# A change to a kernel

A Trainium2 kernel in Tile. Each change is traced through the code before it is run; then its result is given, and at the end why.

## The inputs

From the reference program:

~~~python
D_MODEL = 1024
BATCH = 1
SEQ = 256
DEPTH = 1
CHUNK = 64
N_META = 16
BLOCK = math.gcd(N_META, CHUNK)
N_MIXERS = 2
N_LAYERS_A = (DEPTH + N_MIXERS - 1) // N_MIXERS
N_LAYERS_B = DEPTH // N_MIXERS
EPS = 1e-6
D_FF = 2816
A_HEADS = 8
A_DK = D_MODEL // 2 // A_HEADS
A_DV = D_MODEL // A_HEADS
A_CONV = 4
A_QK = A_HEADS * A_DK
A_V = A_HEADS * A_DV
A_COLS = 2 * A_QK + 2 * A_V + 2 * A_HEADS
B_HEADS = 8
B_DK = 128
B_DV = D_MODEL // B_HEADS
B_F = B_HEADS * B_DK
B_I = B_HEADS * B_DV
B_COLS = 2 * B_F + 2 * B_I
DEPTH_2 = 2
N_A_LAYERS = DEPTH_2 // 2
N_B_LAYERS = DEPTH_2 - N_A_LAYERS
NEG_INF = -1e30
GDN_QK_HEADS = 8
GDN_V_HEADS = 16
GDN_HEAD_DIM = 128
GDN_QK_DIM = GDN_QK_HEADS * GDN_HEAD_DIM
GDN_V_DIM = GDN_V_HEADS * GDN_HEAD_DIM
GDN_CONV_DIM = 2 * GDN_QK_DIM + GDN_V_DIM
GDN_IN_DIM = GDN_CONV_DIM + GDN_V_DIM + 2 * GDN_V_HEADS
GDN_CONV_WIDTH = 4
GDN_CHUNK = 64
SWA_Q_HEADS = 16
SWA_KV_HEADS = 4
SWA_GROUP = SWA_Q_HEADS // SWA_KV_HEADS
SWA_WINDOW = 128
def setup_inputs(seed=0):
    out = dict(first_inputs(seed))
    for name, value in second_inputs(seed + 1).items():
        if name != "x":
            out[name + "_2"] = value
    return out
def setup_inputs(seed=0):
    import zlib
    import numpy as np
    out = dict(_drawn_inputs(seed))
    spreads = {}
    factors = {'a_conv_b': 3.451,
     'a_norm_w_2': 4.205,
     'a_out_norm_w_2': 6.774,
     'kv_norm_w_2': 8.0,
     'b_norm_w_2': 8.0,
     'b_sinks_2': 197.091,
     'ffn_norm_w_2': 4.184,
     'ffn_conv_b_2': 4.063,
     'final_norm_w_2': 22.533,
     'rel_bias_table_2': 3.201}
    for name, (base, spread) in spreads.items():
        noise = np.random.default_rng([zlib.crc32(name.encode()), seed]).standard_normal(out[name].shape)
        drawn = base * np.exp(spread * noise) if base else spread * noise
        out[name] = jnp.asarray(drawn.astype(out[name].dtype))
    for name, factor in factors.items():
        out[name] = (out[name] * factor).astype(out[name].dtype)
    return out
~~~

## The kernel

This version passes the check below. Parts that the changes do not touch are left out, as marked.

~~~python
import math
from contextlib import ExitStack, contextmanager
import numpy as np
import concourse.bass as bass
import concourse.tile as tile
from concourse import mybir
from concourse._compat import with_exitstack
F32 = mybir.dt.float32
F32R = mybir.dt.float32r
I32 = mybir.dt.int32
AF = mybir.ActivationFunctionType
ALU = mybir.AluOpType
AX = mybir.AxisListType
PSUM = bass.MemoryType.PSUM
DRAM = bass.MemoryType.DRAM
D = 1024
KD = 8
NM = 16
SEQ = 256
TT = NM + SEQ
KF = 22
EPS = 1e-6
NEG = -1e30
G_COL = 0
AC_W = 96
AC_B = AC_W + 32
GC_W = AC_B + 8
FC_W = GC_W + 128
FC_B = FC_W + 2 * 132
# ... lines 30 to 38 stand in the diff
NKC = 512
class Weave:
    def __init__(self, pe, dve):
        self.pe, self.fill_dve = pe, dve
        self.now = self.dve = self.block = self.pool = 0.0
        self.done, self.fillers, self.chains, self.active, self.delayed = set(), [], [], [], []
        self.free = [0.0] * 8
    def mark(self, *name):
        self.done.add(name)
    def work(self, d, after=0.0):
        self.dve = max(self.dve, self.now + after) + d
        return self.dve
    def later(self, gen, t):
        self.delayed.append([t, gen])
    def gate(self, depth):
        while self.now < self.free[-depth]:
            yield self.free[-depth]
    def step(self):
        while self.fillers:
            try:
                r = next(self.fillers[0])
            except StopIteration:
                self.fillers.pop(0)
                return True
            self.block = 1e9
            if r is None:
                self.now += self.pe
                self.work(self.fill_dve)
                return True
            if isinstance(r, float):
# ... lines 69 to 72 left out
    def advance(self, c, pool):
        try:
            cost, lat, d = next(c[1])
            self.now += cost
            c[0] = (self.work(d) if d else self.now) + lat
        except StopIteration:
            pool.remove(c)
    def need(self, name):
        while name not in self.done:
            ready = [c for c in self.delayed if c[0] <= self.now]
            if ready:
                self.advance(ready[0], self.delayed)
            elif not self.step():
                self.now = min([c[0] for c in self.delayed] + [self.block])
    def run(self, conc):
        while self.chains or self.active or self.delayed or self.fillers:
            for c in list(self.chains):
                if len(self.active) < conc and all(d in self.done for d in c[0]):
                    self.active.append([self.now, c[1]])
                    self.chains.remove(c)
            pick = None
            for pool in (self.delayed, self.active):
                for c in pool:
                    if pick is None and c[0] <= self.now:
                        pick = (c, pool)
            if pick is not None:
                self.advance(*pick)
            elif not self.step():
                self.now = min([c[0] for c in self.delayed + self.active] + [self.block])
@with_exitstack
def stack_kernel(ctx, tc, w, xt, cols, rows, gw, baw, rel, kc, kb, out):
    nc = tc.nc
    V, S, P_, T_ = nc.vector, nc.scalar, nc.gpsimd, nc.tensor
    const = ctx.enter_context(tc.tile_pool(name="const", bufs=1))
    wraw = ctx.enter_context(tc.tile_pool(name="wraw", bufs=4))
    wspl = ctx.enter_context(tc.tile_pool(name="wspl", bufs=5))
    act_p = ctx.enter_context(tc.tile_pool(name="act", bufs=1))
    wk = ctx.enter_context(tc.tile_pool(name="wk", bufs=2))
    sm = ctx.enter_context(tc.tile_pool(name="sm", bufs=2))
    pp = ctx.enter_context(tc.tile_pool(name="pp", bufs=1, space=PSUM))
    rot = [0]
    def ps_mm(tag=None):
        if tag is None:
            rot[0] += 1
            tag = "st" if rot[0] % 3 == 0 else "mm"
        return pp.tile([128, 512], F32, name=tag, tag=tag, bufs=2 if tag == "st" else 4)
    def ps_ax():
        return pp.tile([128, 512], F32, name="ax", tag="ax", bufs=2)
    def after(first, then):
# ... lines 122 to 127 stand in the diff
    whole = {}
    def in_extra(u):
        return state["extra"] is not None and u < state["end"] and u % 8 in (1, 4, 7)
    def load_half(u, raw=None):
        if raw is None:
            raw = whole.get(u)
            if raw is None:
                raw = wraw.tile([128, 1024], F32, name="raw", tag="raw")
            lastw[0] = nc.sync.dma_start(out=raw, in_=w[u // 2, :, (u % 2) * 1024:(u % 2) * 1024 + 1024])
        if u in whole:
            state["half"][u] = (raw, None, None)
            return
        pool = state["extra"] if in_extra(u) else wspl
        hi = pool.tile([128, 1024], F32R, name="whi", tag="whi")
        lo = pool.tile([128, 1024], F32R, name="wlo", tag="wlo")
        for c in ((0, 512), (512, 1024)):
            S.copy(hi[:, c[0]:c[1]], raw[:, c[0]:c[1]])
        for c in ((0, 512), (512, 1024)) if u == 0 else ((0, 1024),):
            V.tensor_tensor(out=lo[:, c[0]:c[1]], in0=raw[:, c[0]:c[1]], in1=hi[:, c[0]:c[1]].bitcast(F32),
                            op=ALU.subtract)
        state["half"][u] = (hi, lo, pool)
    @contextmanager
    def more_weights(first, tiles):
        with tc.tile_pool(name="wx", bufs=3) as pool:
            state["extra"], state["end"] = pool, (first + tiles) // 8
            yield
            state["extra"] = None
    def ahead(cur, want):
        while state["next"] < NH and state["next"] <= want:
            u = state["next"]
            extra = in_extra(u)
            live = [v for v in range(cur, u) if state["half"][v][2] is (state["extra"] if extra else wspl)]
# ... lines 160 to 163 left out
    def wtile(base, i):
        t = base + i
        hf = t // 8
        u = hf
# ... lines 168 to 171 left out
        ahead(hf, u)
        hi, lo, _ = state["half"][hf]
        c = (t % 8) * 128
        return hi[:, c:c + 128], None if lo is None else lo[:, c:c + 128]
# ... lines 176 to 188 left out
    for u in range(1, 4):
        raws.append(wraw.tile([128, 1024], F32, name="raw", tag="raw"))
# ... lines 191 to 211 left out
    def mm3(ps, wt, x, first, last):
        hi, lo = wt
        xhh, xll = x
        T_.matmul(ps, hi, xhh, start=first, stop=False)
        T_.matmul(ps, hi, xll, start=False, stop=False)
        lastmm[0] = T_.matmul(ps, lo, xhh, start=False, stop=last)
# ... lines 218 to 222 left out
    def proj(base, nm, kt, rhs, T, evac, group=0, mid=None, pss=None):
        m = 0
        if group:
# ... lines 226 to 235 left out
            if mid is not None:
# ... lines 237 to 255 left out
    def warm(ps, n, dep=None):
        for _ in range(n):
            ins = T_.matmul(ps[:, 0:128], ones, ones, start=True, stop=True)
            if dep is not None:
                after(dep, ins)
    class Norm:
# ... lines 262 to 266 left out
        def add(self, src, warm=True):
            a = self.acc[:, :self.T]
            if self.pe is not None:
# ... lines 270 to 277 left out
            else:
# ... lines 279 to 282 left out
                else:
                    self.last = sq
# ... lines 285 to 288 left out
        def finish(self, half=False, act=True, fill=(0, 0)):
# ... lines 290 to 296 left out
            if pa is None:
                pa = ps_ax()
                for src in (self.acc, self.last):
                    for i, o in enumerate(offs):
                        ins = T_.matmul(pa[:, i:i + 1], src[:, o:o + 128], ones[:, 0:1],
                                        start=src is self.acc and i == 0, stop=src is self.last and i == n - 1)
                if fill[0]:
                    warm(pw, fill[0], ins)
# ... lines 305 to 314 left out
            for i, o in enumerate(offs):
                wd = NM if (T == TT and i == 0) else 128
                ins = T_.transpose(pb[:, o:o + wd], rt[:wd, i:i + 1].to_broadcast([wd, 128]), ident[:wd, :wd])
            if fill[1]:
                warm(pw, fill[1], ins)
# ... lines 320 to 344 left out
    def down(base, kt, rhs, T, t0, post, fin, group=0, pss=None):
        if post is None:
# ... lines 347 to 365 left out
    def ffn(base, T, t0, rb, conv, post, fin, group=4, gi=None):
        with tc.tile_pool(name="hid", bufs=1) as hp, more_weights(base, 66 * KD):
# ... lines 368 to 370 left out
            def evac(m, ps):
# ... lines 372 to 375 left out
                if conv is None:
# ... lines 377 to 397 left out
            proj(base, 2 * KF, KD, xrhs(t0), T, evac, group=group, mid=None if gi is None else lambda: rescale(gi, t0, rb))
# ... lines 399 to 411 left out
    nc.gpsimd.dma_start(out=rowt, in_=bass.AP(tensor=rows.tensor, offset=rows.offset, ap=[[0, 128], [1, 64]]))
# ... lines 413 to 425 left out
    def lnsig(x, n, pool, dep=None):
# ... lines 427 to 429 left out
        ins = S.activation(out=e, in_=a, func=AF.Exp, scale=-1.0)
        if dep is not None:
            after(dep, ins)
# ... lines 433 to 448 left out
    with tc.tile_pool(name="ml", bufs=1) as mp, tc.tile_pool(name="mw", bufs=2) as mq, more_weights(base, 32 * KD):
# ... lines 450 to 545 left out
        def exp_after(ins):
            after(lastsilu[0], ins)
# ... lines 548 to 617 left out
            if i % 2 == 0:
                ogp(4 + i // 2)
                if i < 6:
                    sc(i // 2 + 1)
            if i:
                fin_head(i - 1)
        fin_head(7)
        base += 24 * KD
        down(base, 8, lambda k: (hh[:, k, :], hl[:, k, :]), SEQ, NM, (3, False), fin, group=4)
        base += 8 * KD
    _, rb = n2.finish()
    gdr = ctx.enter_context(tc.tile_pool(name="gdr", bufs=1, space=DRAM))
    UG = 4 * 129 * 32
    ud = [gdr.tile([16, UG], F32, name=f"ud{i}") for i in range(2)]
    xyd = [gdr.tile([64, 32, 64], F32, name=f"xyd{i}") for i in range(2)]
    n3 = []
    gv = ctx.enter_context(ExitStack())
    gvp = gv.enter_context(tc.tile_pool(name="gv", bufs=1))
    gx_ = gvp.tile([128, 4096], F32, name="gx", tag="Vn")
    xg = gx_[:, 0:2048].rearrange("p (k t) -> p k t", k=KD)
    u0 = base // 8 + 66
    whole.update({u0: gx_[:, 2048:3072], u0 + 1: gx_[:, 3072:4096], u0 + 2: None, u0 + 3: None})
    def fin(m):
        S.activation(out=xg[:, m, :], in_=h[:, m, NM:], func=AF.Identity, scale=gcol(6, m))
        if m == 0:
            n3.append(Norm(SEQ, True))
        n3[0].add(h[:, m, NM:])
    ffn(base, SEQ, NM, rb, None, (5, True), fin)
    base += 66 * KD
    _, rb = n3[0].finish()
# ... lines 648 to 656 stand in the diff
        pss = ps_mm("mm")
        qT, kT = {}, {}
        def conv4(c, ps, scaled=True):
            if not scaled:
                zr = wk.tile([128, TT], F32, name="zr", tag="sq", bufs=3)[:, :SEQ]
                V.tensor_tensor(out=zr, in0=ps, in1=rb[:, :SEQ], op=ALU.mult)
                ps = zr
            wc = lambda tap: colt[:, GC_W + tap * 32 + c:GC_W + tap * 32 + c + 1]
            y = wk.tile([128, TT], F32, name="gy", tag="fu0", bufs=3)[:, :SEQ]
            S.activation(out=y, in_=ps, func=AF.Copy, scale=wc(3))
            for d in (1, 2, 3):
                V.scalar_tensor_tensor(out=y[:, d:], in0=ps[:, :SEQ - d], scalar=wc(3 - d), in1=y[:, d:],
# ... lines 669 to 675 stand in the diff
                return ps_mm()
            nfill[0] += 1
            return ps_mm("st") if nfill[0] % 3 else ps_ax()
        tanh0 = [None]
        def tanh_silu(dst, y):
            t = wk.tile([128, TT], F32, name="vs", tag="fu1", bufs=2)[:, :SEQ]
            tanh0[0] = S.activation(out=t, in_=y, func=AF.Tanh, scale=0.5)
            V.scalar_tensor_tensor(out=dst, in0=t, scalar=1.0, in1=y, op0=ALU.add, op1=ALU.mult)
        def ev_qk(m, ps):
            y = conv4((m + 8) % 16, ps, m >= 4)
# ... lines 686 to 694 stand in the diff
            yield 0.0, 1.0, 0.0
            for i in range(2):
                T_.matmul(pss[:, i * 16 + m:i * 16 + m + 1], sq[:, i * 128:i * 128 + 128], ones[:, 0:1],
                          start=True, stop=True)
            fill.mark("q", m)
            yield 0.43, 0.0, 0.0
        def qkp(m):
            late = ("g",) in fill.done
            yield from fill.gate(3)
            ps = ps_fill(late)[:, :SEQ]
            b0 = base + pos["kq"[m // 8], m % 8] * KD
            for k in range(KD):
                mm3(ps, wtile(b0, k), xrhs(NM)(k), k == 0, k == KD - 1)
                yield
            ev_qk(m, ps)
        def vp(m):
            late = ("g",) in fill.done
            yield from fill.gate(3)
            ps = ps_fill(late)[:, :SEQ]
            b0 = base + pos["v", m] * KD
            for k in range(KD):
                mm3(ps, wtile(b0, k), xrhs(NM)(k), k == 0, k == KD - 1)
# ... lines 717 to 725 stand in the diff
            pt = ps_ax()
            for i in range(2):
                T_.transpose(pt[:, i * 128:i * 128 + 128], y[:, i * 128:i * 128 + 128], ident)
            for i in range(2):
                S.activation(out=Vn[:, i, m, :], in_=pt[:, i * 128:i * 128 + 128], func=AF.Copy,
                             scale=nkh[:, i, m // 2:m // 2 + 1])
            fill.mark("v", m)
            yield 0.43, 0.0, 0.0
        bar = gp.tile([32, SEQ], F32, name="bar")
        bab = gp.tile([128, 2, 32], F32, name="bab")
        def first():
            pss4 = [ps_mm()[:, :SEQ] for _ in range(4)]
            for k in range(KD):
                for j in range(4):
                    t = 4 * k + j
                    T_.matmul(pss4[j], wtile(base, t)[0], xg[:, k, :], start=k == 0, stop=k == KD - 1)
            psb = ps_ax()
            for k in range(KD):
                T_.matmul(psb[:32, :SEQ], bat[:, 32 * k:32 * k + 32], xg[:, k, :], start=k == 0, stop=k == KD - 1)
            V.tensor_tensor(out=bar, in0=psb[:32, :SEQ], in1=rb[:32, :SEQ], op=ALU.mult)
            rescale(6, NM, rb)
            for j in range(4):
                ev_qk(j, pss4[j])
        def gates():
            yield 0.0, 0.8, 0.0
            pbt = ps_ax()
            for i in range(2):
                T_.transpose(pbt[:, i * 32:i * 32 + 32], bar[:, i * 128:i * 128 + 128], ident[:32, :32])
            V.tensor_copy(bab, pbt[:, 0:64].rearrange("p (a b) -> p a b", a=2))
            yield 0.2, 0.3, 0.2
            fill.mark("b")
        ssk = gp.tile([128, 2, 8], F32, name="ssk")
        nq2 = gp.tile([128, 2, 8], F32, name="nq2")
        nk = gp.tile([128, 2, 8], F32, name="nk")
        nkh = gp.tile([128, 2, 8], F32, name="nkh")
        rk2 = gp.tile([128, 2, 8], F32, name="rk2")
        ax_ = gp.tile([128, 2, 16], F32, name="ax_")
        ea = gp.tile([128, 16], F32, name="ea")
        gg = gp.tile([128, 2, 16], F32, name="gg")
        bt = gp.tile([128, 2, 16], F32, name="bt")
        cc = gp.tile([128, 2, 16], F32, name="cc")
        cn = gp.tile([128, 2, 16], F32, name="cn")
        gc = gp.tile([128, 2, 16], F32, name="gc")
        gx = gp.tile([128, 16], F32, name="gx")
        def norms():
            psv = pss[:, 0:32].rearrange("p (a b) -> p a b", a=2)
            V.tensor_scalar(out=ssk, in0=psv[:, :, 0:8], scalar1=4.0 * EPS, scalar2=None, op0=ALU.add)
            sskf = ssk.rearrange("p a b -> p (a b)")
            rk = rsqrt_dve(sskf, 16, gp)
            V.tensor_tensor(out=nk.rearrange("p a b -> p (a b)"), in0=sskf, in1=rk, op=ALU.mult)
            V.tensor_scalar(out=nkh, in0=nk, scalar1=0.5, scalar2=None, op0=ALU.mult)
            V.reciprocal(rk2.rearrange("p a b -> p (a b)"), sskf)
            fill.mark("n")
            yield 0.0, 0.0, 2.4
        def norms_q():
            psv = pss[:, 0:32].rearrange("p (a b) -> p a b", a=2)
            V.tensor_scalar(out=nq2, in0=psv[:, :, 8:16], scalar1=4.0 * EPS, scalar2=4.0 * 128.0 * EPS,
                            op0=ALU.add, op1=ALU.mult)
            yield 0.0, 0.0, 0.1
            fill.mark("nq")
        def gates2():
            V.tensor_tensor(out=ax_, in0=bab[:, :, 16:32],
                            in1=rowt[:, 16:32].unsqueeze(1).to_broadcast([128, 2, 16]), op=ALU.add)
            axf = ax_.rearrange("p a b -> p (a b)")
            lg = lnsig(axf, 32, gp)
            V.tensor_scalar(out=axf, in0=axf, scalar1=0.0, scalar2=None, op0=ALU.max)
            V.scalar_tensor_tensor(out=axf, in0=lg, scalar=2.0, in1=axf, op0=ALU.mult, op1=ALU.add)
            after(tanh0[0], S.activation(out=ea, in_=rowt[:, 32:48], func=AF.Exp))
            V.scalar_tensor_tensor(out=gg, in0=ax_, scalar=-1.0, in1=ea.unsqueeze(1).to_broadcast([128, 2, 16]),
                                   op0=ALU.mult, op1=ALU.mult)
            S.activation(out=bt, in_=bab[:, :, 0:16], func=AF.Exp, scale=-1.0)
            btf = bt.rearrange("p a b -> p (a b)")
            V.tensor_scalar(out=btf, in0=btf, scalar1=1.0, scalar2=None, op0=ALU.add)
            V.reciprocal(btf, btf)
            for i in range(2):
                V.tensor_tensor(out=cc[:, i, :].rearrange("p (a b) -> p a b", b=2),
# ... lines 802 to 808 stand in the diff
            T_.matmul(pgc[:, 32:48], ones, gg[:, 0, :], start=True, stop=True)
            V.tensor_copy(gc, pgc[:, 0:32].rearrange("p (a b) -> p a b", a=2))
            V.tensor_tensor(out=gx, in0=pgc[:, 32:48], in1=gc[:, 0, :], op=ALU.subtract)
            yield 0.3, 0.3, 0.2
            fill.mark("g")
        N21, A, zs, hhs, hls = {}, {}, {}, {}, {}
        def urows(g):
            t = ud[g // 16]
            return bass.AP(tensor=t.tensor, offset=t.offset + (g % 16) * UG, ap=[[128, 128], [UG, 2], [1, 128]])
        def zp(m):
            yield from fill.gate(3)
            ps = ps_fill(True)[:, :SEQ]
            b0 = base + pos["z", m] * KD
            for k in range(KD):
                mm3(ps, wtile(b0, k), xrhs(NM)(k), k == 0, k == KD - 1)
                yield
            t = wk.tile([128, TT], F32, name="zt", tag="fu1", bufs=2)[:, :SEQ]
            S.activation(out=t, in_=ps, func=AF.Tanh, scale=0.5)
# ... lines 827 to 833 stand in the diff
            pk = ps_mm("mm")
            T_.matmul(pk[:, 0:256], kt[:, 0:128], kt, start=True, stop=True)
            T_.matmul(pk[:, 256:384], kt[:, 128:256], kt[:, 128:256], start=True, stop=True)
            pq = ps_mm("mm")
            T_.matmul(pq[:, 0:256], kt[:, 0:128], qt, start=True, stop=True)
            T_.matmul(pq[:, 256:384], kt[:, 128:256], qt[:, 128:256], start=True, stop=True)
            pqm = gq.tile([128, 2, 128], F32, name="pqm", tag="pqm", bufs=1)
            V.tensor_tensor(out=pqm, in0=pq[:, 0:384].rearrange("p (a b) -> p a b", a=3)[:, 0:3:2, :],
                            in1=tri.unsqueeze(1).to_broadcast([128, 2, 128]), op=ALU.mult)
            U, A[q8], N21[q8] = [unit(), unit()], [unit(), unit(), unit()], unit()
            pgs = ps_mm("mm")
            for j in range(2):
                vh = 2 * q8 + j
                pg = pgs[:, j * 256:j * 256 + 256]
                for i in range(2):
                    T_.transpose(pg[:, i * 128:i * 128 + 128], gc[:, i, vh:vh + 1].to_broadcast([128, 128]), ident)
                dc = gq.tile([128, 384], F32, name="dc", tag="dc", bufs=2)
                for i in range(2):
                    S.activation(out=dc[:, i * 256:i * 256 + 128], in_=pg[:, i * 128:i * 128 + 128], func=AF.Relu,
                                 scale=-1.0, bias=gc[:, i, vh:vh + 1])
                S.activation(out=dc[:, 128:256], in_=pg[:, 128:256], func=AF.Exp, bias=gx[:, vh:vh + 1])
                dv = dc.rearrange("p (a b) -> p a b", a=3)[:, 0:3:2, :]
                S.activation(out=dv, in_=dv, func=AF.Exp, scale=-1.0)
                for i in range(2):
                    V.scalar_tensor_tensor(out=U[j][:, i * 128:i * 128 + 128], in0=pk[:, i * 256:i * 256 + 128],
                                           scalar=cn[:, i, vh:vh + 1], in1=dc[:, i * 256:i * 256 + 128],
                                           op0=ALU.mult, op1=ALU.mult)
                t = fill.work(0.8)
                fill.later(ustore(q8, j, U[j]), t + 0.5)
                V.tensor_tensor(out=N21[q8][:, j * 128:j * 128 + 128], in0=pk[:, 128:256], in1=dc[:, 128:256],
                                op=ALU.mult)
# ... lines 865 to 876 stand in the diff
        def front(hf):
            for q8 in range(4 * hf, 4 * hf + 4):
                while ("q", 8 + q8) not in fill.done:
                    yield 0.0, 0.5, 0.0
                yield from stage1(q8)
            fill.mark("f", hf)
        B = gp.tile([128, 32, 32], F32, name="B", tag="B")
        Z = gp.tile([128, 32, 32, 2], F32, name="Z", tag="Z")
        P_.memset(Z, 0.0)
        P_.memset(Z.rearrange("p a b t -> p (a b t)")[:, 0:2048:66], 1.0)
        tmp = gp.tile([128, 256], F32, name="tmp")
        lastinv = [None]
# ... lines 889 to 900 stand in the diff
                t = tmp[pr, 0:n * (i + 1)].rearrange("p (r j) -> p r j", r=n)
                ins = P_.tensor_tensor(out=t, in0=X[:, i, 0:i + 1].unsqueeze(1).to_broadcast([64, n, i + 1]),
                                 in1=B[pr, i, i + 1:32].unsqueeze(2).to_broadcast([64, n, i + 1]), op=ALU.mult)
                if first is None and lastinv[0] is not None:
                    after(lastinv[0], ins)
                first = ins
# ... lines 907 to 914 stand in the diff
            u = [unit(), unit()]
            for j in range(2):
                nc.sync.dma_start(out=u[j], in_=urows(4 * q8 + 2 * j))
            t = max(fill.now, turn[0])
            turn[0] = t + 5.0
            yield 0.0, t - fill.now, 0.0
            if q8 < 6:
                XY = xyt[q8 % 3]
            elif q8 == 6:
                XY = gp.tile([128, 4, 256], F32, name="XY", tag="B")
                P_.memset(XY, 0.0)
            else:
                XY = gp.tile([128, 2048], F32, name="XY", tag="Z")[:, 0:1024].rearrange("p (g c) -> p g c", g=4)
# ... lines 928 to 937 stand in the diff
            def us(g, r0, nr, c0, ncl):
                return u[g // 2][r0:r0 + nr, (g % 2) * 128 + c0:(g % 2) * 128 + c0 + ncl]
            r32 = unit()[:, 0:128].rearrange("p (g n) -> p g n", g=4)
            pr = ps_mm("mm")
            for b in (0, 64):
                for g in range(4):
                    ins = T_.matmul(pr[b + 32:b + 64, g * 32:g * 32 + 32], us(g, b, 32, b + 32, 32), X[b:b + 32, g, b:b + 32],
                                    start=True, stop=True)
                    if b == 0 and g == 0:
                        after(lastmm[0], ins)
            for b in (32, 96):
                S.copy(r32[b:b + 32], pr[b:b + 32, 0:128].rearrange("p (g n) -> p g n", g=4))
            yield 0.5, 0.9, 0.0
            px = ps_mm("mm")
            for b in (0, 64):
                for g in range(4):
                    T_.matmul(px[b:b + 32, g * 32:g * 32 + 32], r32[b + 32:b + 64, g, :],
                              Y[b + 32:b + 64, g, b + 32:b + 64], start=True, stop=True)
                for g in range(4 if b == 0 else 0):
                    T_.matmul(px[b + 32:b + 64, g * 32:g * 32 + 32], Y[b + 32:b + 64, g, b + 32:b + 64],
                              r32[b + 32:b + 64, g, :], start=True, stop=True)
            for b in (0, 64):
# ... lines 960 to 966 stand in the diff
                T_.matmul(pr[64:128, g * 64:g * 64 + 64], us(g, 0, 64, 64, 64), X[0:64, g, 0:64], start=True, stop=True)
            S.copy(r64[64:128], pr[64:128, 0:256].rearrange("p (g n) -> p g n", g=4))
            yield 0.43, 0.7, 0.0
            px = ps_mm("mm")
# ... lines 971 to 977 stand in the diff
            pcs = [unit(), unit()]
            pc = [pcs[g // 2][:, (g % 2) * 128:(g % 2) * 128 + 128] for g in range(4)]
            fill.need(("v", 2 * q8))
            fill.need(("v", 2 * q8 + 1))
            pw = ps_mm("mm")
            for j in range(2):
                vh = 2 * q8 + j
                T_.matmul(pw[:, j * 128:j * 128 + 128], Y[:, 2 * j], Vn[:, 0, vh, :], start=True, stop=True)
                S.activation(out=pc[2 * j], in_=pw[:, j * 128:j * 128 + 128], func=AF.Copy,
                             scale=cc[:, 0, vh:vh + 1])
            yield 0.43, 1.0, 0.0
            pw2 = ps_mm("mm")
            for j in range(2):
                T_.matmul(pw2[:, j * 128:j * 128 + 128], n21[:, j * 128:j * 128 + 128], pc[2 * j],
# ... lines 992 to 998 stand in the diff
                T_.matmul(pw3[:, j * 128:j * 128 + 128], Y[:, 2 * j + 1], Vn[:, 1, vh, :], start=True, stop=True)
                S.activation(out=pc[2 * j + 1], in_=pw3[:, j * 128:j * 128 + 128], func=AF.Copy,
                             scale=cc[:, 1, vh:vh + 1])
            yield 0.43, 1.0, 0.0
            yield from outp(q8, pc)
        def outp(q8, pc):
            aa = A.pop(q8)
            po = ps_mm("mm")
            ss = sm.tile([128, 4], F32, name="ss", tag="ss")
            for j in range(2):
                o0 = j * 256
                T_.matmul(po[:, o0:o0 + 128], aa[j][:, 0:128], pc[2 * j], start=True, stop=True)
                T_.matmul(po[:, o0 + 128:o0 + 256], aa[2][:, j * 128:j * 128 + 128], pc[2 * j], start=True, stop=False)
                T_.matmul(po[:, o0 + 128:o0 + 256], aa[j][:, 128:256], pc[2 * j + 1],
                          start=False, stop=True)
            obs = [unit(), unit()]
            ob = [obs[g // 2][:, (g % 2) * 128:(g % 2) * 128 + 128] for g in range(4)]
            for g in range(4):
                S.activation(out=ob[g], in_=po[:, g * 128:g * 128 + 128], func=AF.Square,
                             accum_out=ss[:, g:g + 1])
            rv = sm.tile([128, 4], F32, name="rv", tag="rv")
            V.scalar_tensor_tensor(out=rv.rearrange("p (j i) -> p j i", j=2),
                                   in0=ss.rearrange("p (j i) -> p j i", j=2), scalar=4.0 / 128.0,
                                   in1=nq2[:, :, q8].unsqueeze(1).to_broadcast([128, 2, 2]),
                                   op0=ALU.mult, op1=ALU.add)
# ... lines 1024 to 1030 stand in the diff
            for j in range(2):
                vh = 2 * q8 + j
                fill.need(("z", vh))
                y = gq.tile([128, 256], F32, name="gyo", tag="gyo", bufs=1)
                V.scalar_tensor_tensor(out=y, in0=pt[:, j * 256:j * 256 + 256], scalar=colt[:, WO_C:WO_C + 1],
# ... lines 1036 to 1042 stand in the diff
            while any(("v", m) not in fill.done for m in range(16)):
                yield ("v",)
            acc = [ps_mm("st"), ps_mm("st"), ps_ax(), ps_ax()]
            pss = [acc[j // 2][:, (j % 2) * SEQ:(j % 2) * SEQ + SEQ] for j in range(KD)]
            for k in range(16):
                while ("h", k // 2) not in fill.done:
                    yield ("h", k // 2)
                for j in range(KD):
                    mm3(pss[j], wtile(base_o, KD * k + j), (hhs[k], hls[k]), k == 0 and j % 2 == 0, k == 15 and j % 2 == 1)
                    yield
            for j in range(KD):
                ev_o(j, pss[j])
        def ev_o(m, ps):
# ... lines 1056 to 1061 stand in the diff
        fill.chains = [([("q", 4)], gates()), ([("q", m) for m in range(8)], norms()),
                       ([("q", m) for m in range(8, 16)], norms_q()), ([("n",), ("b",)], gates2()),
                       ([("g",)], front(0)), ([("s", 0)], invert(0)), ([("f", 0)], front(1)),
                       ([("s", 1), ("s", 0)], invert(1))]
        for q8 in range(8):
            cond = [("i", q8 // 4)]
            if 3 <= q8 < 6:
# ... lines 1069 to 1074 stand in the diff
    n5 = Norm(SEQ)
    def fin(m):
        prep(m, 7, NM)
        n5.add(h[:, m, NM:])
    bctx = ctx.enter_context(ExitStack())
    bp = bctx.enter_context(tc.tile_pool(name="bias", bufs=1))
    relt = bp.tile([32, 16], F32, name="relt")
    kbt = bp.tile([33, 384], F32, name="kbt")
    msk = bp.tile([16, 384], F32, name="msk")
    bv = bp.tile([16, 384], F32, name="bv")
    Tb = bp.tile([128, 16, 256], F32, name="Tb")
    bvd = gdr.tile([16, 16, 384], F32, name="bvd")
    def bias_in():
        nc.gpsimd.dma_start(out=relt, in_=rel)
        nc.gpsimd.dma_start(out=kbt, in_=kb)
        nc.gpsimd.dma_start(out=msk, in_=bass.AP(tensor=kb.tensor, offset=kb.offset + 32 * 384, ap=[[0, 16], [1, 384]]))
    def bias_rows():
        pb = ps_ax()
        T_.matmul(pb[:16, 0:384], relt, kbt[:32, :], start=True, stop=True)
        V.tensor_tensor(out=bv, in0=pb[:16, 0:384], in1=msk, op=ALU.add)
        nc.gpsimd.dma_start(out=bvd.rearrange("q h x -> h q x"), in_=bv.unsqueeze(1).to_broadcast([16, 16, 384]))
    pace = bp.tile([128, 16], F32, name="pace")
    def bias_tile(a):
        P_.tensor_copy(pace[:, a:a + 1], newest[0].bitcast(F32))
        nc.gpsimd.dma_start(out=Tb[8 * a:8 * a + 8], in_=bass.AP(
            tensor=bvd.tensor, offset=bvd.offset + (a % 2) * 8 * (16 * 384 - 1) + 127 - 16 * (a // 2), ap=[[16 * 384 - 1, 8], [384, 16], [1, 256]]))
    background[:] = [bias_in, lambda: None, bias_rows, lambda: None]
    for a in range(16):
        background += [lambda a=a: bias_tile(a)]
    ffn(base, SEQ, NM, rb, 0, None, fin, gi=9)
# ... lines 1105 to 1110 left out
    with more_weights(base, 20 * KD), tc.tile_pool(name="at", bufs=1) as ap_, tc.tile_pool(name="aw", bufs=2) as aq:
        kk = ap_.tile([128, 2, SEQ], F32, name="kk")
        vt = ap_.tile([128, 2, 256], F32, name="vt")
        hh = ap_.tile([128, 8, SEQ], F32R, name="ahh")
        hl = ap_.tile([128, 8, SEQ], F32R, name="ahl")
        def ev_kv(m, ps):
            if m < 2:
                V.tensor_tensor(out=kk[:, m, :], in0=ps, in1=rb[:, :SEQ], op=ALU.mult)
            else:
# ... lines 1120 to 1124 left out
                for i in range(2):
                    S.activation(out=vt[:, i, (m - 2) * 128:(m - 2) * 128 + 128], in_=pt[:, i * 128:i * 128 + 128],
                                 func=AF.Copy, scale=rt[:, i:i + 1])
        proj(base, 4, KD, xrhs(NM), SEQ, ev_kv, group=4)
# ... lines 1129 to 1137 left out
        def hq_of(m, hf):
            return (m if m < 4 else m + 4) + 4 * hf
        def sco(m):
# ... lines 1141 to 1144 left out
            for c0, c1, i, n in ((0, 128, 0, 128), (128, 384, 1, 256)):
                for hf in range(2):
                    pr = slice(64 * hf, 64 * hf + 64)
                    T_.matmul(pq[hf][:, c0:c1], qt[pr, 128 * i:128 * i + 128], kk[pr, (h0 + 4 * hf) // 8, 0:n],
                              start=True, stop=True)
            for hf in range(2):
                hq, ps_ = h0 + 4 * hf, pq[hf]
# ... lines 1152 to 1156 left out
                V.reduce_max(out=mx[:, hf, 0:1], in_=s[:, 0:128], axis=AX.X)
                V.reduce_max(out=mx[:, hf, 1:2], in_=s[:, 128:384], axis=AX.X)
                ss.append(s)
# ... lines 1160 to 1162 left out
            for hf in range(2):
                hq = h0 + 4 * hf
                sk = rowt[:, 48 + hq:49 + hq]
                s = ss[hf]
                V.tensor_scalar(out=nm[:, hf, :], in0=mx[:, hf, :], scalar1=sk, scalar2=-1.0,
                                op0=ALU.max, op1=ALU.mult)
                S.activation(out=s[:, 0:128], in_=s[:, 0:128], func=AF.Exp, bias=nm[:, hf, 0:1],
                             accum_out=dn[:, hf, 0:1])
                S.activation(out=s[:, 128:384], in_=s[:, 128:384], func=AF.Exp, bias=nm[:, hf, 1:2],
                             accum_out=dn[:, hf, 1:2])
                S.activation(out=es[:, hf, :], in_=nm[:, hf, :], func=AF.Exp, bias=sk)
# ... lines 1174 to 1176 left out
        def pv(m):
            ss, dn = pts.pop(m)
            pTs = []
            for hf in range(2):
                pt = ps_ax()
                for i in range(3):
                    T_.transpose(pt[:, i * 128:i * 128 + 128], ss[hf][:, i * 128:i * 128 + 128], ident)
                pT = aq.tile([128, 384], F32, name="pT", tag="pT", bufs=3)
                S.copy(pT, pt[:, 0:384])
                pTs.append(pT)
            po = ps_mm("mm" if m >= 6 else None)
            for hf in range(2):
                kv = hq_of(m, hf) // 4
                v0 = vt[:, 0, kv * 64:kv * 64 + 64]
                v1 = vt[:, 1, kv * 64:kv * 64 + 64]
                pT = pTs[hf]
                o0 = hf * 64
# ... lines 1194 to 1249 left out
def layout(inputs):
# ... lines 1251 to 1263 left out
    parts += [_tiles(gi[:, :6144], [dict(k=8, q=0, v=16, z=32)[kind] + m for kind, m in GD_ORDER], 4),
# ... lines 1265 to 1304 left out
def kernel(**inputs):
# ... lines 1306 to 1310 left out
    for n, a in arrs.items():
        arrays[f"in_{n}"] = a
        args[n] = nc.dram_tensor(f"in_{n}", a.shape, mybir.dt.from_np(a.dtype), kind="ExternalInput").ap()
    out = nc.dram_tensor("out_t", (128, 8, SEQ), F32, kind="ExternalOutput").ap()
# ... lines 1315 to 1320 left out
~~~

## The check

Each version is built for the chip and then run in the instruction-level simulator with its race detector on. The run must end, and the outputs must be finite and agree with the reference within bounds. A version can fail by a data race, a semaphore race, a deadlock, NaN or inf, wrong values, a read of memory that it has not written, or a refusal by the build. The simulator fills memory that was never written with NaN and refuses most reads of bytes that still belong to an earlier tile. Tile gives a tile its slot at its first write; tiles of one tag take their slots in the order in which the code first writes them, while other ready work may be reordered; a deadlock over slots is found when the kernel is built.

## Change 1, to the kernel above

~~~diff
--- before.py
+++ after.py
@@ -30,9 +30,9 @@
 WO_C = FC_B + 88
 NCOL = WO_C + 1
 LOOK = 3
-INVERT_COST = 55.0
-GD_ORDER = [(kind, m) for kind, a, b in (("k", 0, 8), ("q", 0, 4), ("z", 0, 8), ("q", 4, 8), ("z", 8, 16), ("v", 0, 16))
-            for m in range(a, b)]
+INVERT_COST = 51.0
+GD_ORDER = [(kind, m) for kind, a, b in (("k", 0, 8), ("q", 0, 4), ("z", 0, 8), ("q", 4, 8)) for m in range(a, b)]
+GD_ORDER += [km for m in range(8) for km in (("v", m), ("z", 8 + m))] + [("v", m) for m in range(8, 16)]
 K_ID = 0
 K_TRI = 128
 K_ML = 256
@@ -122,6 +122,17 @@
         tc.add_manual_dep(then.ins, first.ins.name,
                           mybir.DependencyInfo(mybir.DependencyClass.NoSync, mybir.DependencyReason.DATA),
                           reason="order")
+    class InOrder:
+        last = None
+        def keep(self, ins):
+            if self.last is not None:
+                after(self.last, ins)
+            self.last = ins
+            return ins
+        def matmul(self, *a, **k):
+            return self.keep(nc.tensor.matmul(*a, **k))
+        def transpose(self, *a, **k):
+            return self.keep(nc.tensor.transpose(*a, **k))
     lastw, lastmm = [None], [None]
     state = {"next": 0, "half": {}, "extra": None, "end": 0}
     NH = 2 * w.shape[0]
@@ -648,9 +659,9 @@
     n4 = Norm(SEQ)
     with tc.tile_pool(name="gd", bufs=1) as gp, tc.tile_pool(name="gw", bufs=2) as gq:
         def unit():
-            return gp.tile([128, SEQ], F32, name="u1k", tag="u1k", bufs=55)
+            return gp.tile([128, SEQ], F32, name="u1k", tag="u1k", bufs=56)
         def unit_r():
-            return gp.tile([128, SEQ], F32R, name="u1k", tag="u1k", bufs=55)
+            return gp.tile([128, SEQ], F32R, name="u1k", tag="u1k", bufs=56)
         Vn = gvp.tile([128, 2, 16, 128], F32, name="Vn", tag="Vn")
         bat = unit()
         nc.gpsimd.dma_start(out=bat, in_=baw.rearrange("p a b -> p (a b)"))
@@ -669,7 +680,7 @@
                                        op0=ALU.mult, op1=ALU.add)
             return y
         pos = {km: i for i, km in enumerate(GD_ORDER)}
-        fill = Weave(pe=0.32, dve=0.14)
+        fill = Weave(pe=0.355, dve=0.155)
         nfill = [0]
         def ps_fill(late):
             if not late:
@@ -686,9 +697,9 @@
             dst = unit()
             (kT if m < 8 else qT)[m % 8] = dst
             tanh_silu(dst, y)
-            t = fill.work(1.2 if m >= 4 else 1.55)
+            t = fill.work(1.43 if m >= 4 else 1.85)
             fill.free.append(t)
-            fill.later(sumsq(m, dst), fill.work(0.34, t + 0.6 - fill.now) + 0.3)
+            fill.later(sumsq(m, dst), fill.work(0.47, t + 0.6 - fill.now) + 0.3)
         def sumsq(m, src):
             sq = wk.tile([128, TT], F32, name="sq", tag="sq", bufs=3)
             S.activation(out=sq[:, :SEQ], in_=src, func=AF.Square)
@@ -717,9 +728,9 @@
                 yield
             y = conv4(16 + m, ps)
             tanh_silu(y, y)
-            t = fill.work(1.2)
+            t = fill.work(1.43)
             fill.free.append(t)
-            fill.later(vt(m, y), fill.work(0.34, t + 0.6 - fill.now) + 0.3)
+            fill.later(vt(m, y), fill.work(0.47, t + 0.6 - fill.now) + 0.4)
         def vt(m, y):
             while ("n",) not in fill.done:
                 yield 0.0, 0.5, 0.0
@@ -802,7 +813,7 @@
                                 in0=bt[:, i, :].rearrange("p (a b) -> p a b", b=2),
                                 in1=rk2[:, i, :].unsqueeze(2).to_broadcast([128, 8, 2]), op=ALU.mult)
             V.tensor_scalar(out=cn, in0=cc, scalar1=-1.0, scalar2=None, op0=ALU.mult)
-            yield 0.0, 1.5, 3.6
+            yield 0.0, 1.5, 5.0
             pgc = ps_ax()
             for i in range(2):
                 T_.matmul(pgc[:, i * 16:i * 16 + 16], tri, gg[:, i, :], start=True, stop=True)
@@ -827,7 +838,7 @@
             z = unit()
             V.scalar_tensor_tensor(out=z, in0=t, scalar=1.0, in1=ps, op0=ALU.add, op1=ALU.mult)
             zs[m] = z
-            fill.free.append(fill.work(0.34, 0.7))
+            fill.free.append(fill.work(0.42, 0.7))
             fill.mark("z", m)
         def stage1(q8):
             kt, qt = kT.pop(q8), qT.pop(q8)
@@ -865,12 +876,18 @@
                 V.tensor_tensor(out=A[q8][2][:, j * 128:j * 128 + 128], in0=pq[:, 128:256], in1=dc[:, 128:256],
                                 op=ALU.mult)
                 V.tensor_tensor(out=A[q8][j].rearrange("p (a b) -> p a b", a=2), in0=pqm, in1=dv, op=ALU.mult)
-                fill.work(1.1)
+                fill.work(1.17)
                 yield 0.86, 0.3, 0.0
         stored = [0]
         def ustore(q8, j, u):
             (nc.gpsimd if q8 < 4 else nc.scalar).dma_start(out=urows(4 * q8 + 2 * j), in_=u)
             stored[0] += 1
+            if stored[0] % 4 == 0 and stored[0] <= 8:
+                bload(stored[0] // 4 - 1)
+            if stored[0] == 16:
+                yield 0.0, 4.0, 0.0
+                bload(2)
+                bload(3)
             if stored[0] % 8 == 0:
                 fill.mark("s", stored[0] // 8 - 1)
             yield 0.0, 0.0, 0.0
@@ -889,12 +906,15 @@
         xyt = [gp.tile([128, 4, 256], F32, name=f"XY{i}") for i in range(3)]
         for t in xyt:
             P_.memset(t, 0.0)
+        def bload(q):
+            pr = slice(32 * q, 32 * q + 32)
+            (nc.gpsimd if q < 2 else nc.scalar).dma_start(out=B[pr], in_=bass.AP(
+                tensor=ud[q // 2].tensor, offset=ud[q // 2].offset + 32 * (q % 2) * 129 * 32,
+                ap=[[129 * 32, 32], [128, 32], [1, 32]]))
         def invert(hf):
             p0 = 64 * hf
             pr = slice(p0, p0 + 64)
             X, Y = Z[pr, :, :, 0], Z[pr, :, :, 1]
-            nc.gpsimd.dma_start(out=B[pr], in_=bass.AP(tensor=ud[hf].tensor, offset=ud[hf].offset,
-                                                     ap=[[129 * 32, 64], [128, 32], [1, 32]]))
             first = None
             for i in range(31):
                 n = 31 - i
@@ -907,8 +927,8 @@
                 P_.tensor_tensor(out=X[:, i + 1:32, 0:i + 1], in0=X[:, i + 1:32, 0:i + 1], in1=t, op=ALU.add)
             lastinv[0] = P_.tensor_copy(Y, X.rearrange("p i j -> p j i"))
             nc.gpsimd.dma_start(out=xyd[hf], in_=Z[pr].rearrange("p a b t -> p a (b t)"))
-            fill.pool = max(fill.pool, fill.now + 6.0) + INVERT_COST
-            yield 0.0, fill.pool + 6.0 - fill.now, 0.0
+            fill.pool = max(fill.pool + 3.0, fill.now + 8.0) + INVERT_COST
+            yield 0.0, fill.pool + 8.0 - fill.now, 0.0
             fill.mark("i", hf)
         turn = [0.0]
         def levels(q8):
@@ -928,10 +948,11 @@
                 P_.memset(XY, 0.0)
             src = xyd[q8 // 4]
             for a in range(4):
-                ins = nc.sync.dma_start(out=XY[32 * a:32 * a + 32, :, 64 * a:64 * a + 64], in_=bass.AP(
+                ins = nc.scalar.dma_start(out=XY[32 * a:32 * a + 32, :, 64 * a:64 * a + 64], in_=bass.AP(
                     tensor=src.tensor, offset=src.offset + (16 * (q8 % 4) + a) * 2048,
                     ap=[[64, 32], [4 * 2048, 4], [1, 64]]))
                 after(lastw[0], ins)
+                after(lastmm[0], ins)
             xyv = XY.rearrange("p g (c t) -> p g c t", t=2)
             X, Y = xyv[:, :, :, 0], xyv[:, :, :, 1]
             yield 0.0, 3.0, 0.0
@@ -960,7 +981,7 @@
                 V.tensor_copy(Y[b:b + 32, :, b + 32:b + 64], px[b:b + 32, 0:128].rearrange("p (g n) -> p g n", g=4))
                 if b == 0:
                     V.tensor_copy(X[32:64, :, 0:32], px[32:64, 0:128].rearrange("p (g n) -> p g n", g=4))
-            yield 1.0, 0.4, 0.8
+            yield 0.9, 0.5, 0.9
             r64 = unit().rearrange("p (g n) -> p g n", g=4)
             pr = ps_mm("mm")
             for g in range(4):
@@ -971,7 +992,7 @@
             for g in range(4):
                 T_.matmul(px[0:64, g * 64:g * 64 + 64], r64[64:128, g, :], Y[64:128, g, 64:128], start=True, stop=True)
             V.tensor_copy(Y[0:64, :, 64:128], px[0:64, 0:256].rearrange("p (g n) -> p g n", g=4))
-            yield 0.43, 0.4, 0.3
+            yield 0.43, 0.5, 0.42
             yield from solve(q8, Y)
         def solve(q8, Y):
             n21 = N21.pop(q8)
@@ -992,7 +1013,7 @@
                           start=True, stop=True)
             V.tensor_tensor(out=Vn[:, 1, 2 * q8:2 * q8 + 2, :], in0=Vn[:, 1, 2 * q8:2 * q8 + 2, :],
                             in1=pw2[:, 0:256].rearrange("p (a b) -> p a b", a=2), op=ALU.subtract)
-            yield 0.43, 0.4, 0.34
+            yield 0.47, 0.5, 0.42
             pw3 = ps_mm("mm")
             for j in range(2):
                 vh = 2 * q8 + j
@@ -1024,7 +1045,7 @@
             ro = rsqrt_dve(rv, 4, sm)
             for g in range(4):
                 S.activation(out=ob[g], in_=po[:, g * 128:g * 128 + 128], func=AF.Copy, scale=ro[:, g:g + 1])
-            yield 1.28, 2.7, 1.2
+            yield 1.34, 4.2, 2.6
             pt = ps_mm("mm")
             for g in range(4):
                 T_.transpose(pt[:, g * 128:g * 128 + 128], ob[g], ident)
@@ -1036,7 +1057,7 @@
                                        in1=zs.pop(vh), op0=ALU.mult, op1=ALU.mult)
                 hhs[vh], hls[vh] = unit_r(), unit_r()
                 split(hhs[vh], hls[vh], y)
-            yield 0.85, 0.8, 1.5
+            yield 0.45, 1.0, 1.8
             fill.mark("h", q8)
         base_o = base + 48 * KD
         def op_all():
@@ -1056,6 +1077,7 @@
             V.tensor_tensor(out=h[:, m, NM:], in0=ps, in1=h[:, m, NM:], op=ALU.add)
             prep(m, 9, NM)
             n4.add(h[:, m, NM:])
+        T_ = InOrder()
         first()
         gen = {"k": qkp, "q": lambda m: qkp(8 + m), "v": vp, "z": zp}
         fill.fillers = [gen[kind](m) for kind, m in GD_ORDER[4:]] + [op_all()]
@@ -1069,6 +1091,7 @@
                 cond.append(("h", q8 - 3))
             fill.chains.append((cond, levels(q8)))
         fill.run(6)
+        T_ = nc.tensor
         base += 64 * KD
     gv.close()
     _, rb = n4.finish()
~~~

### Trace

1. Hunks in order.
- `INVERT_COST` becomes 51.0. `GD_ORDER` interleaves v0..7 with z8..15, with v8..15 last.
- `InOrder` wraps `nc.tensor` and adds a NoSync edge from each PE instruction to the next.
- `u1k` goes from 55 to 56 slots.
- `Weave` costs and several `yield`/`work` numbers change. These alter the emission order.
- `ustore` now calls `bload`. `bload(q)` loads 32 partitions of `B` from `ud[q // 2]`, replacing the 64-partition load in `invert`.
- In `levels`, the XY loads move from the sync queue to the scalar queue and gain an edge from `lastmm[0]`.
- `T_ = InOrder()` is set around `first()` and `fill.run(6)`, then restored.

2. `GD_ORDER`. The first list has 8+4+8+4 = 24 entries, the second 16, the third 8: 48 in all. That agrees with `base_o = base + 48 * KD`. Each of z8..15 and v0..15 appears once. The host side packs with the same list (`for kind, m in GD_ORDER], 4`), and the kernel takes `pos` from it, so weights and consumers move together. `first()` takes the first four, k0..3, unchanged. Values are consistent.

3. Does `bload` read the right bytes? `UG` = 4*129*32 = 16512 and the partition step is 129*32 = 4128 = UG/4. Partition p therefore means matrix p//4, diagonal block p%4 (4128 = 32 rows of 128 plus 32 columns). The old load took 64 of these from offset 0.
- q=0: offset 0, matrices 0..7, into `B[0:32]`.
- q=1: offset 32*4128 = 8*UG, matrices 8..15, into `B[32:64]`.
- q=2 and q=3: the same offsets in `ud[1]`, into `B[64:96]` and `B[96:128]`.

Both sides are 32x32x32. The last element of q=0 is 31*4128+31*128+31 = 131967, below 8*UG = 132096. The mapping equals the old one.

4. Are those bytes written by then? `ustore(q8, j)` writes two matrices from 4*q8+2*j. After 4 stores, matrices 0..7 are out and `bload(0)` follows. After 8, `bload(1)`. After 16, one yield, then `bload(2)` and `bload(3)`. The count is right only if the stores run in order. Their times are `fill.work(0.8) + 0.5`, and `self.dve` never falls, so times rise in append order, and both `need` and `run` take the first ready entry. The store precedes the load in program order, and Tile's tracking on the DRAM tile supplies the wait for completion. That wait is needed for q=2,3, where store and load share the scalar queue: the Trainium skill's DMA page says one queue does not order a read behind a write, and that only the completion semaphore does.

5. Does `invert` see B? `fill.mark("s", ...)` stands after the bloads in the same generator, also on the 16th store, since `stored[0]` stays 16 across the yield. `invert(0)` waits for ("s",0), `invert(1)` for ("s",1) and ("s",0). The later tile of tag "B" (q8 == 6) comes under condition ("i",1), after `invert(1)` is emitted. The names `bload` and `B` are bound before `fill.run(6)`. Writing `B[64:]` while `invert(0)` reads `B[0:64]` touches other partitions; a conservative tracker would only make it wait on Pool work that needs nothing later.

6. XY on the scalar queue. Destination and source are unchanged. SBUF and DRAM operands are legal for an HWDGE issue. `xyd` is written by the gpsimd DMA emitted in `invert`, earlier in code because of ("i", q8//4), so the read is tracked. Both `after` edges point from already emitted instructions, so they cannot close a cycle alone. Head-of-line blocking on ACT waits for Pool or DMA work emitted earlier.

7. `InOrder`. `after` and `nc` are closed over from `stack_kernel`; `T_` is one of its locals, so nested functions see the rebinding. `keep` returns the instruction, so `lastmm[0] = T_.matmul(...)` and the `ins` uses still hold. All edges go forward. The danger is slots: PE can no longer run a later matmul early to free a bank. So the emission order itself must fit 4 "mm", 2 "st" and 2 "ax".

8. "mm" around `stage1`. `pss` holds one from the first `sumsq` to `norms_q`. `stage1` holds `pk`, `pq`, `pgs` at once, giving 4. A fifth would be a `qkp` tile taken with `late` false and still accumulating when `front(0)` starts; its remaining matmuls would then lie behind `pgs` in the chain, a real deadlock. Does the model time allow it?
- `first()` puts four times 1.85+0.6+0.47 = 2.92 on DVE: 11.68.
- Each later q/k filler adds 8*0.155+1.43+0.6+0.47 = 3.74. After k7 dve is about 26.6, so q 7 is marked near 28.
- By then q0 and q1 have been emitted and dve is about 34. `norms` adds 2.4 and `gates2` 5.0, so it resumes near 44; its last step queues behind more DVE work, and "g" comes near 50.
- q3 passes `gate(3)` on q0's time of about 29 and ends near 33.

So about 15 us of model time separate q3 from "g". After q3 come z0..7, which use `ps_fill(True)`, and q4..7 start after "g". The fifth tile does not arise.

9. Other PSUM tags. A running filler holds one "st" or one "ax"; `vt` takes one "ax" and reads it before yielding, so two suffice even with v and z interleaved. `op_all` takes all of "st" and "ax", but only behind `while any(("v", m) not in fill.done ...)` and after every z filler; `levels`, `solve` and `outp` then use "mm" alone and read each tile before the next yield.

10. `u1k`. Once the fronts are over, `A` and `N21` hold 32 and `zs` at most 16: 48. Three levels hold 6 `u`, and r32/r64 come one at a time per level, staggered by `turn[0] = t + 5.0`: about 56 at worst. The new order finishes z8..15 later, so fewer z live when levels begin. Each finished head gives back 4+2 and takes 4. This fits, with little slack. The added slot is 1 KiB per partition; the space total cannot be formed from the printed lines.

11. `Vn` now gets its first write earlier. It shares tag "Vn" with `gx_`, whose readers (`xg` and the whole halves) are in `first()`, emitted before the fillers. `nkh` is guarded by `while ("n",) not in fill.done`.

12. Weighing: no certain fault appears. The riskiest access is `bload`'s read of `ud`, closed by `stored[0]` being counted after each store and by the mark that follows it. The residual risk is a slot deadlock under the PE chain, for which the estimate leaves room in "mm" and little in `u1k`. The forecast is a pass.

Verdict before the run: it passes the check (chance of passing: 80 in 100).

### Result

The version passed the check. It also gave the right result on a Trainium2 chip.

## Why change 1 passed

A near version read memory that it had not written, or went out of bounds:

~~~text
RuntimeError: Attempt to read data for sbuf tensor B_6819 (id: 836) accessed memory that's potentially conflicting with
  - wlo_6423 (line 153, id: 768)
~~~

From that version to this one:

~~~diff
--- before.py
+++ after.py
@@ -660,7 +660,7 @@
     with tc.tile_pool(name="gd", bufs=1) as gp, tc.tile_pool(name="gw", bufs=2) as gq:
         def unit():
-            return gp.tile([128, SEQ], F32, name="u1k", tag="u1k", bufs=55)
+            return gp.tile([128, SEQ], F32, name="u1k", tag="u1k", bufs=56)
         def unit_r():
-            return gp.tile([128, SEQ], F32R, name="u1k", tag="u1k", bufs=55)
+            return gp.tile([128, SEQ], F32R, name="u1k", tag="u1k", bufs=56)
         Vn = gvp.tile([128, 2, 16, 128], F32, name="Vn", tag="Vn")
         bat = unit()
@@ -885,10 +885,10 @@
             if stored[0] % 4 == 0 and stored[0] <= 8:
                 bload(stored[0] // 4 - 1)
+            if stored[0] == 16:
+                yield 0.0, 4.0, 0.0
+                bload(2)
+                bload(3)
             if stored[0] % 8 == 0:
                 fill.mark("s", stored[0] // 8 - 1)
-                yield 0.0, 4.0, 0.0
-                if stored[0] == 16:
-                    bload(2)
-                    bload(3)
             yield 0.0, 0.0, 0.0
         def front(hf):
~~~

The easiest place to break is the order between `bload` and `invert`. `invert(1)` multiplies by `B[pr, i, i + 1:32]` on partitions 64 to 127, and only `bload(2)` and `bload(3)` fill them. `invert(1)` starts once ("s", 1) and ("s", 0) are marked. In this version the 16th store runs `yield 0.0, 4.0, 0.0`, then both bloads, and only then `fill.mark("s", stored[0] // 8 - 1)`. So the loads come before the reads in program order, and Tile adds the waits.

In the near version the mark stood before that `yield`. `run` could then emit `invert(1)` during the 4.0 delay, before the loads. A dependency tracker that follows program order has no earlier write to order such a read behind. The message fits: a read of `B_6819` hit bytes that still belonged to `wlo_6423`, a weight tile of an earlier pool. The message names no instruction, but only `invert` reads `B`, and `invert(0)` follows `bload(0)` and `bload(1)` in both versions, so the reader is `invert(1)`. The other difference, 55 against 56 slots of `u1k`, adds no write of `B`.

The rule comes from the code and the message: where a load has moved out of its consumer, the mark that releases the consumer must follow the emission of the load. The addresses hold too: q=0 ends at 131967, below 8*UG = 132096. The load also needs the store's completion wait, since the DMA page says one queue does not order a read behind a write.

The trace in hindsight. The forecast was right. Steps 4 and 5 decided it: they place the mark after the bloads, "also on the 16th store", which is exactly where the near version differs. Recounted: 16 stores; 31*4128+31*128+31 = 131967; 11.68 after `first()`; 3.74 for each later q/k filler; 26.64 after k7. Step 10's "Three levels" is not a bound that the code sets: `levels(6)` and `levels(7)` wait only for ("i", 1), so up to five can be open at once.

Steps 8 and 10 rested on estimates: "g" near 50, and "about 56 at worst", which leaves out `pcs` and `obs` and guesses how many levels and z tiles overlap. The run settles both doubts: no slot deadlock in "mm" or `u1k` under the PE chain. The left-out lines of `Weave.step` enter step 8's timing.

To carry over. When a load moves out of its consumer into a generator that yields, check that the mark which releases the consumer comes after the load on every trip, the last one included. A tracker that follows program order cannot order a read emitted before its write.
